# A change to a kernel

A Trainium2 kernel in raw Bass. Each change is traced through the code before it is run; then its result is given, and at the end why.

## The inputs

From the reference program:

~~~python
D_MODEL = 1024
BATCH = 1
SEQ = 512
DEPTH = 1
HEAD_DIM = 64
NSA_HEADS = 8
NSA_KV_GROUPS = 2
FOX_HEADS = 8
ROT_DIM = HEAD_DIM // 4
ROPE_THETA = 500000.0
CMP_BLOCK = 32
CMP_STRIDE = 16
SEL_BLOCK = 64
N_SEL = 8
WINDOW = 512
Q_BLOCK = 128
N_EXPERTS = 32
TOP_K = 4
D_FF = D_MODEL
SWIGLU_ALPHA = 1.702
SWIGLU_LIMIT = 7.0
MOE_BLOCK = 128
NORM_EPS = 1e-6
NEG = -1e30
FORCE_BONUS = 1e4
NSA_Q = NSA_HEADS * HEAD_DIM
NSA_KV = NSA_KV_GROUPS * HEAD_DIM
NSA_GATE = NSA_HEADS * 3
FOX_W = FOX_HEADS * HEAD_DIM
IN_SIZES = [NSA_Q, NSA_KV, NSA_KV, NSA_KV, NSA_KV, NSA_KV, NSA_KV, NSA_GATE, FOX_W, FOX_W, FOX_W, FOX_HEADS, D_MODEL, D_MODEL]
IN_COLS = sum(IN_SIZES)
IN_SPLITS = [int(v) for v in np.cumsum(IN_SIZES)[:-1]]
kernel_name = 'hybrid_nsa_fox_moe_block'
_drawn_inputs = setup_inputs
def setup_inputs(seed: int = 0) -> dict:
    key = jax.random.key(seed)
    ks = jax.random.split(key, 20)
    L, D, E, F = DEPTH, D_MODEL, N_EXPERTS, D_FF
    nrm = lambda k, shape: jax.random.normal(k, shape, jnp.float32)
    return {
        'x': nrm(ks[0], (BATCH, SEQ, D)),
        'positions': jax.random.randint(ks[1], (BATCH, 1), 0, 1024, jnp.int32) + jnp.arange(SEQ, dtype=jnp.int32)[None, :],
        'norm1_g': 1.0 + 0.02 * nrm(ks[2], (L, D)),
        'w_in': nrm(ks[3], (L, D, IN_COLS)) * D ** -0.5,
        'cmp_pos_emb': 0.1 * nrm(ks[4], (L, 2, CMP_BLOCK, HEAD_DIM)),
        'cmp_w1': nrm(ks[5], (L, 2, CMP_BLOCK * HEAD_DIM, HEAD_DIM)) * (CMP_BLOCK * HEAD_DIM) ** -0.5,
        'cmp_w2': nrm(ks[6], (L, 2, HEAD_DIM, HEAD_DIM)) * HEAD_DIM ** -0.5,
        'fox_f_bias': 2.0 + 0.5 * nrm(ks[7], (L, FOX_HEADS)),
        'w_proj_nsa': nrm(ks[8], (L, NSA_Q, D)) * NSA_Q ** -0.5,
        'w_proj_fox': nrm(ks[9], (L, FOX_W, D)) * FOX_W ** -0.5,
        'w_out': nrm(ks[10], (L, D, D)) * D ** -0.5,
        'norm2_g': 1.0 + 0.02 * nrm(ks[11], (L, D)),
        'router_w': nrm(ks[12], (L, D, E)) * D ** -0.5,
        'router_b': 0.01 * nrm(ks[13], (L, E)),
        'expert_w1': nrm(ks[14], (L, E, D, 2 * F)) * D ** -0.5,
        'expert_b1': 0.01 * nrm(ks[15], (L, E, 2 * F)),
        'expert_w2': nrm(ks[16], (L, E, F, D)) * F ** -0.5,
        'expert_b2': 0.01 * nrm(ks[17], (L, E, D)),
        'norm_f_g': 1.0 + 0.02 * nrm(ks[18], (D,)),
    }
def setup_inputs(seed=0):
    import zlib
    import numpy as np
    out = dict(_drawn_inputs(seed))
    spreads = {}
    factors = {'expert_b1': 8.0, 'expert_b2': 8.0, 'norm_f_g': 2.908}
    for name, (base, spread) in spreads.items():
        noise = np.random.default_rng([zlib.crc32(name.encode()), seed]).standard_normal(out[name].shape)
        drawn = base * np.exp(spread * noise) if base else spread * noise
        out[name] = __import__('jax').numpy.asarray(drawn.astype(out[name].dtype))
    for name, factor in factors.items():
        out[name] = (out[name] * factor).astype(out[name].dtype)
    return out
~~~

## The kernel

This version passes the check below. Parts that the changes do not touch are left out, as marked.

~~~python
from contextlib import ExitStack
import numpy as np
import concourse.bass as bass
from concourse import mybir
F32 = mybir.dt.float32
BF16 = mybir.dt.bfloat16
F16 = mybir.dt.float16
I32 = mybir.dt.int32
ALU = mybir.AluOpType
ACT = mybir.ActivationFunctionType
AX = mybir.AxisListType
P = 128
S = 512
D = 1024
NT = S // P
NK = D // P
DH = 64
NH = 8
G = 2
HPG = NH // G
CB, CS = 32, 16
NC = (S - CB) // CS + 1
ROT = DH // 4
E = 32
TOPK = 4
F = D
TG = 32
NG = 3
CAP = NG * TG
MAX_EXTRA = (TOPK * S - 1) // (CAP + 1)
NX = 24
# ... lines 32 to 37 stand in the diff
ALPHA, LIMIT = 1.702, 7.0
SIZES = [NH * DH] + [G * DH] * 6 + [NH * 3] + [NH * DH] * 3 + [NH, D, D]
(C_Q, C_KC, C_VC, C_KS, C_VS, C_KW, C_VW, C_GATE, C_FQ, C_FK, C_FV, C_FF, C_GN, C_GF) = [
    int(v) for v in np.cumsum([0] + SIZES[:-1])]
N_SMALL = C_FQ - C_KC + NH
N_VW = P + NH * 3 + NH
NCP = 32
P_OFF = {3: 0, 2: 512, 0: 896, 1: 1024}
P_LEN = 1280
PT_OFF = {0: 0, 1: 4, 3: 7, 2: 8}
# ... lines 48 to 54 left out
class Steps:
    def __init__(self, eng, sem):
        self.eng, self.sem, self.n, self.turn = eng, sem, 0, 0
# ... lines 58 to 69 left out
BANKS = 8
# ... lines 71 to 76 left out
class Fills:
    def __init__(self, start, names, i=0):
        self.bank = dict(names)
        self.at = {}
        self.per = {W0: 0, W1: 0}
        for n, b in names:
            self.at[n] = start[b] + self.per[b]
            self.per[b] += 1
        self.i = i
# ... lines 86 to 101 left out
def hybrid_block(nc, x, positions, norm1_g, w_in, cmp_pos_emb, cmp_w1, cmp_w2, fox_f_bias, w_proj_nsa,
                 w_proj_fox, w_out, norm2_g, router_w, router_b, expert_w1, expert_b1, expert_w2,
                 expert_b2, norm_f_g, rope_freqs, out):
    with ExitStack() as ctx:
        def sb(name, shape, dt=F32):
            return ctx.enter_context(nc.sbuf_tensor(name, shape, dt))
        def sem(name):
            return ctx.enter_context(nc.semaphore(name))
# ... lines 110 to 114 left out
        ring = sb("ring", [P, 12, 2048])
        stage = ring[:, 6:12, :].rearrange("p a b -> p (a b)")
        ring_f = ring[:, 0:6, :].rearrange("p a b -> p (a b)")
# ... lines 118 to 120 left out
        def staged(at, *dims):
            n = int(np.prod(dims))
            v = stage[:, at:at + n]
# ... lines 124 to 133 left out
        xs = sb("xs", [P, NT, D])
        hT = sb("hT", [P, NK, S])
        mixT = sb("mixT", [P, NK, S])
# ... lines 137 to 140 left out
        oT_nsa = sb("oT_nsa", [P, PAIRS, S])
        oT_fox = sb("oT_fox", [P, PAIRS, S])
        kT_sel_all = sb("kT_sel", [P, G, S])
        kT_win_all = sb("kT_win", [P, G, S])
        kT_sel, kT_win = kT_sel_all[:, 0, :], kT_win_all[:, 0, :]
# ... lines 146 to 152 stand in the diff
            w = P * (t + 1)
            if h == 0:
                return decay_hi[:, P_OFF[t]:P_OFF[t] + w]
            return decay_hi[:, P_LEN:P_LEN + w] if t == 1 else decay_lo[:, P_OFF[t]:P_OFF[t] + w]
        def causal(h, t):
            return mask[:, S - P * (t + 1):S]
        v_fox = sb("v_fox", [P, NT, P])
# ... lines 160 to 172 stand in the diff
        v_cmp = sb("v_cmp", [G * NCP, P])
        gates = sb("gates", [P, NH * 3, NT])
        g1 = sb("g1", [P, NK])
        f_bias = sb("f_bias", [P, NH])
        st = sb("st", [P, 64])
# ... lines 178 to 180 left out
        lf = sb("lf", [P, 3, NT, NH])
# ... lines 182 to 184 left out
        hid = pcT[:, 0:3 * G * NC].rearrange("p (m g c) -> p m g c", m=3, g=G)
        hbias = sb("hbias", [P, 1])
        freq = sb("freq", [P, 1])
        ang = oT_nsa[:, :, :]
        ps = ctx.enter_context(nc.psum_tensor("ps", [P, 8, 512], F32))
        o_bank = ps[:, O_BANK, :]
        def work(b):
            return ps[:, b, :]
        def scores(h, t):
            bank, at = {3: (3 * h, 0), 2: (3 * h + 1, 0), 0: (3 * h + 1, 384), 1: (SHARED, 2 * P * h)}[t]
            return ps[:, bank, at:at + P * (t + 1)]
        def turned_at(h, k):
            return ps[:, SHARED, 2 * P * h:2 * P * (h + 1)] if k == 2 else ps[:, 3 * h + k, :]
# ... lines 198 to 219 left out
        work_full = [sem("work_full%d" % b) for b in range(BANKS)]
        work_free = [sem("work_free%d" % b) for b in range(BANKS)]
# ... lines 222 to 280 left out
        earlier, ones = (v_win[:, n, :].bitcast(F16)[:, 0:P] for n in range(2))
# ... lines 282 to 294 left out
        row_of, row_pad = v_fox[0:CAP, 0, 0:2 * E].rearrange("p (v e) -> p v e", v=2), v_fox[0:CAP, 0, 2 * E:3 * E]
        gate_y = v_fox[:, 1, 0:2 * E].rearrange("p (n e) -> p n e", n=2)
        split = v_fox[0:CAP, 2, :].rearrange("p (e v) -> p e v", v=4)
        zero_sb = hT_f[0:CAP, 3 * D:4 * D]
# ... lines 299 to 305 left out
        xg_rows = [v[:, 0:NG * 256] for v in xg]
        xT_f = [v[:, 0:NG * 256] for v in halves(oTf_f)]
        gT_f = [v[:, 0:NG * 256] for v in halves(hT_f[:, 0:2048])]
        xT, gT = ([v.rearrange("p (g c m) -> p g c m", g=NG, c=NK) for v in w] for w in (xT_f, gT_f))
        yb = [v[:, 0:768] for v in halves(hT_f[:, 2048:4096])]
        gt_b, up_b, sg_b, act_b = (v[:, 0:NG * 256].rearrange("p (g n) -> p g n", g=NG) for v in halves(mix_f))
        def by_chunk(v):
            return v.rearrange("p (g m c) -> p g c m", g=NG, c=NK)
        pc_f = pc[:, :, :, :].rearrange("p t h c -> p (t h c)")
        idx_q = pc_f[:, 0:NG * E].bitcast(I32).rearrange("p (e g) -> p e g", g=NG)
        now_q = [pc_f[:, NG * (E + b):NG * (E + b + 1)].bitcast(I32) for b in range(2)]
        quarter_at = pc_f[:, 104:105]
        table_quarter = table_d.rearrange("a (q d) -> (a q) d", q=4)
# ... lines 319 to 325 stand in the diff
        def turned_x2(u, c, end):
            return ps[:, 5 if u == 2 * NT - 1 and c >= 2 else u, c * P:end * P]
        def routed(t, n):
            return ps[:, 2 * t, n * E:(n + 1) * E]
# ... lines 330 to 339 stand in the diff
        router_loaded = sem("router_loaded")
        mix_full = sem("mix_full")
        mix_sig = sem("mix_sig")
        mix_free = sem("mix_free")
# ... lines 344 to 354 left out
        gates_ready = sem("gates_ready")
        x2_stored = sem("x2_stored")
        pos_full = sem("pos_full")
        hot_ready = sem("hot_ready")
        table_full = sem("table_full")
        rows_ready = sem("rows_ready")
        parts_taken = sem("parts_taken")
        bias_hi = sem("bias_hi")
        bias_rest = sem("bias_rest")
        bias_ready = sem("bias_ready")
# ... lines 365 to 371 stand in the diff
        xg_loaded = [sem("xg_loaded%d" % b) for b in range(2)]
        xT_full = sem("xT_full")
        xg_taken = sem("xg_taken")
        count_taken = sem("count_taken")
        spread_full = sem("spread_full")
        xT_ready = sem("xT_ready")
        gt_ready = sem("gt_ready")
        hc_free = sem("hc_free")
# ... lines 380 to 389 left out
        ov_pe = sem("ov_pe")
# ... lines 391 to 399 left out
        glu_ready = sem("glu_ready")
# ... lines 401 to 404 left out
        b_up_ready = sem("b_up_ready")
        block = ctx.enter_context(nc.Block())
        @block.sync
        def _(sp):
            for t in range(NT):
                sp.dma_start(xs[:, t, :], x_v[:, t, :]).then_inc(rows_loaded[t], 16)
# ... lines 411 to 424 left out
            def load_q(i):
                for a in range(G):
                    sp.dma_start(w_q[:, :, a * DH:(a + 1) * DH],
                                 w_in_v[:, :, bass.ds(C_Q + a * HPG * DH + i * DH, DH)]).then_inc(w_q_loaded, 16)
            def load_gate(c, b):
                for n, at in enumerate((C_GN, C_GF)):
                    sp.dma_start(w_gate[b][n], w_in_v[:, :, bass.ds(at + P * c, P)]).then_inc(w_gate_loaded[b], 16)
# ... lines 432 to 451 left out
            def load_fox(j, part):
                at = (C_FQ, C_FK, C_FV)[part]
                sp.dma_start(w_fox[:, part, :, :], w_in_v[:, :, bass.ds(at + P * j, P)])\
                  .then_inc(w_fv_loaded if part == 2 else w_fqk_loaded, 16)
            def load_decay(j):
                for h in range(2):
                    sp.dma_start(decay_k[h], decay_d[1, bass.ds(2 * j + h, 1), :].partition_broadcast(P)).then_inc(decay_rows, 16)
# ... lines 459 to 476 left out
            with sp.Fori(0, PAIRS - 2) as j:
# ... lines 478 to 483 left out
            def load_mix(c, b):
                w, s = w_mix[b], w_mix_loaded[b]
                for a in range(G):
                    src = w_proj_nsa[0].rearrange("(a i d) n -> a d i n", a=G, d=DH)[a]
                    sp.dma_start(w["pn"][a * DH:(a + 1) * DH, :, :], src[:, :, bass.ds(P * c, P)]).then_inc(s, 16)
                src = w_proj_fox[0].rearrange("(k p) n -> p k n", p=P)
                sp.dma_start(w["pf"][:, :, :], src[:, :, bass.ds(P * c, P)]).then_inc(s, 16)
# ... lines 491 to 495 left out
            with sp.Fori(0, NK // 2 - 1) as i:
# ... lines 497 to 500 left out
            sp.dma_start(g2, norm2_g[0].rearrange("(c p) -> p c", p=P), allow_slow_non_contiguous=True)\
              .then_inc(router_loaded, 16)
            sp.dma_start(g2k, norm2_g[0].rearrange("(p c) -> p c", p=P)).then_inc(router_loaded, 16)
# ... lines 504 to 518 stand in the diff
            def store_x2(t):
# ... lines 520 to 561 stand in the diff
                        src = expert_w1[0].rearrange("e (p c) n -> e p c n", p=P)[bass.ds(e, 1), :, c, :]
                        sp.dma_start(ring[:, c, :], src.rearrange("e p n -> (e p) n")).then_inc(ov_w, 16)
                    for c in range(4):
                        src = expert_w2[0].rearrange("e (p s k) n -> e p s (k n)", p=P, k=2)[bass.ds(e, 1), :, c, :]
                        sp.dma_start(ring[:, NK + c, :], src.rearrange("e p n -> (e p) n")).then_inc(ov_w, 16)
# ... lines 567 to 577 left out
        def _(pool):
# ... lines 579 to 591 left out
            half = ROT // 2
# ... lines 593 to 607 left out
            for m, fill in ((cmp_neg, NEG), (cmp_one, 0.0)):
                pool.affine_select(out=m[:, :, :, :], in_=m[:, :, :, :], compare_op=ALU.is_ge, fill=fill, base=1 - CB,
                                   pattern=[[P, NT], [0, 2], [-CS, NCP]], channel_multiplier=1).then_inc(consts, 1)
# ... lines 611 to 613 left out
            def rope_part(src):
                pool.tensor_tensor(ropeT, src, rope_cos[:, :], ALU.mult).then_inc(pool_rope, 1)
# ... lines 616 to 624 left out
            def nsa(i, last):
                take(cmp_weighted, i + 1)
                pool.tensor_tensor(pc[:, :, :, :], pc[:, :, :, :], cmp_one[:, :, :, :], ALU.mult).then_inc(cmp_masked, 1)
# ... lines 628 to 677 left out
            for j in range(3):
                part = pick[E * j:E * (j + 1), :, :]
                pool.wait_ge(consts2, 5 + j)
                pool.affine_select(out=part, in_=part, compare_op=ALU.is_equal, fill=0.0, base=0,
                                   pattern=[[-1, E], [0, TG]], channel_multiplier=1).then_inc(consts2, 1)
# ... lines 683 to 691 left out
            def now_gather(e, b):
                at = idx_q[:, e, :] if isinstance(e, int) else idx_q[:, bass.ds(e, 1), :].rearrange("p a g -> p (a g)")
                pool.tensor_copy(now_q[b], at).then_inc(now_ready, 1)
# ... lines 695 to 709 left out
            def picked(to, e, b, signal):
                row = pick[:, e, :] if isinstance(e, int) else pick[:, bass.ds(e, 1), :].rearrange("p a m -> p (a m)")
                pool.tensor_copy(to[:, b, :], row).then_inc(signal, 1)
# ... lines 713 to 737 left out
            pool.wait_ge(x2_stored, 16 * (NT + 1))
# ... lines 739 to 774 left out
        def _(act):
            def evacuated(fills, name, ops):
                b, n = fills(name)
                act.wait_ge(work_full[b], n + 1)
                for out_ap, at, *scale in ops:
                    src = at(work(b))
# ... lines 781 to 783 left out
            for t in range(NT):
                act.wait_ge(rows_loaded[t], 16)
                act.activation(xn[:, t, :], xs[:, t, :], ACT.Square, accum_out=ss1[:, t:t + 1]).then_inc(squares, 1)
# ... lines 787 to 792 left out
            for k, name in enumerate(("kc", "vc")):
                b, n = pre(name)
                act.wait_ge(work_full[b], n + 1)
                for g in range(G):
                    src = work(b)[g * DH:(g + 1) * DH, :]
                    act.activation(kv_c[0:DH, k, g, :], src, ACT.Copy).then_inc(act_step, 1)
                    last = act.activation(kv_c[DH:P, k, g, 0:S - 1], src[:, 1:S], ACT.Copy)
                last.then_inc(work_free[b], 1)
                if k == 0:
                    act.wait_ge(angles, 1)
                    act.activation(rope_sin[:, :], ang[:, 0, :], ACT.Sin).then_inc(sines, 1)
                    act.activation(rope_cos[:, :], ang[:, 1, :], ACT.Sin).then_inc(sines, 1)
# ... lines 805 to 814 left out
            for k in range(2):
                b, n = pre("vw%d" % k)
                act.wait_ge(work_full[b], n + 1)
                src, tt = work(b)[:, 0:2 * N_VW].rearrange("p (t n) -> p t n", t=2), slice(2 * k, 2 * k + 2)
                act.activation(lf[:, 0, tt, :], src[:, :, N_VW - NH:], ACT.Copy).then_inc(act_step, 1)
                act.activation(v_win[:, tt, :], src[:, :, 0:P], ACT.Copy).then_inc(act_step, 1)
# ... lines 821 to 828 left out
            def take_gates(c):
                take_gate(pre, c, 0, "gn%d" % c)
                take_gate(pre, c, 1, "gf%d" % c)
# ... lines 832 to 870 left out
            def take_o(to, n, values):
                act.wait_ge(pT_free, values + 1)
                act.activation(to[:, n, :] if isinstance(n, int) else
                               to[:, bass.ds(n, 1), :].rearrange("p a s -> p (a s)"), o_bank, ACT.Copy).then_inc(o_free, 1)
# ... lines 875 to 913 left out
            def split_bias(c):
# ... lines 915 to 922 left out
                elif c == 5:
                    act.wait_ge(bias_hi, 4)
                    for n, cols in enumerate(b_cols):
                        act.activation(bias[E:2 * E, cols], b_mid[n], ACT.Copy).then_inc(bias_ready, 1)
                    for n, cols in enumerate(b_cols):
# ... lines 928 to 934 left out
            for u in range(2 * NT):
                t, n = u // 2, u % 2
                half = slice(n * 512, (n + 1) * 512)
                act.wait_ge(x2_ready, u + 1)
                act.activation(junk, xs[:, t, half], ACT.Square, accum_out=ss_half[:, u:u + 1]).then_inc(squares, 1)
# ... lines 940 to 943 left out
                if n:
                    act.wait_ge(rs2_ready, t + 1)
                    if t == NT - 1:
                        act.wait_ge(table_stored, 16 * NT)
                        act.wait_ge(x2_stored, 16 * NT)
                    act.activation(xn2[:, t, :], xs[:, t, :], ACT.Copy, scale=rs2[:, t:t + 1]).then_inc(x_normed, 1)
                    act.wait_ge(shifted, t + 1)
# ... lines 951 to 956 stand in the diff
                act.activation(sg_b, gt_b, ACT.Sigmoid, scale=ALPHA).then_inc(sg_ready, 1)
            def take_y(e, b, k):
                act.wait_ge(w2_used, 4 * e + 4)
                if not (isinstance(k, int) and k == 0):
                    act.wait_ge(y_stored[b], 32 * k)
                act.wait_ge(idx_ready, 6)
                for n, cols in enumerate((slice(0, 512), slice(512, 768))):
                    gate = gate_y[:, n, e:e + 1] if isinstance(e, int) else gate_y[:, n, bass.ds(e, 1)]
# ... lines 965 to 971 left out
            with act.Fori(0, (E - 4) // 2) as i:
# ... lines 973 to 983 left out
            with act.Fori(0, MAX_EXTRA) as o:
                with act.If(total > o):
                    for b in range(2):
                        act.wait_ge(y_stored[b], 32 * E // 2)
                    act.wait_ge(ov_pe, 5 * o + 4)
                    act.activation(b_up, ps[:, NG, :], ACT.Copy).then_inc(b_up_ready, 1)
                    act.wait_ge(ov_dve, 3 * o + 2)
                    act.activation(sg_b, gt_b, ACT.Sigmoid, scale=ALPHA).then_inc(ov_act, 1)
                    act.wait_ge(ov_pe, 5 * o + 5)
# ... lines 993 to 1011 left out
        def _(pe):
# ... lines 1013 to 1036 left out
            for name, at in (("kc", C_KC), ("vc", C_VC), ("ks", C_KS), ("kw", C_KW)):
# ... lines 1038 to 1040 left out
                matmuls(w, small(at, P), first_hT if name == "kc" else lambda c: hT[:, c, :], NK).then_inc(full, 1)
# ... lines 1042 to 1056 left out
            def swapped(fills, name, src):
                w, full = bank(fills, name)
                pe.sem_inc(pe_took, 1)
                pe.matmul(w, swap[:, :], src, start=True, stop=True).then_inc(full, 1)
# ... lines 1061 to 1106 left out
            def scored(u, q, k):
                for h, t in SCORE_ORDER:
                    rows = slice(DH * h, DH * (h + 1))
# ... lines 1110 to 1122 left out
            def valued(u, v, first, last):
                for n, kt in enumerate((0, 1, 3, 2)):
# ... lines 1125 to 1128 left out
                    at = PT_OFF[kt] * P
# ... lines 1130 to 1133 left out
            for b in range(BANKS):
                pe.wait_ge(work_free[b], (len(PRE) - b + BANKS - 1) // BANKS)
# ... lines 1136 to 1147 left out
            def part_q(fills, loaded, first, end):
                if first == 0:
                    pe.wait_ge(w_q_loaded, loaded)
# ... lines 1151 to 1282 left out
            def fill_table(t, part):
# ... lines 1284 to 1294 left out
                ins.then_inc(table_full, 1)
            def fill_gates():
                pe.wait_ge(gates_ready, NT)
                pe.matmul(late_of(0, E).rearrange("p e v -> p (e v)"), one_hot[:, 0, :], no_value[:, 0:3 * E], start=True, stop=False,
                          skip_group_check=True)
                for e in range(E):
                    ins = pe.matmul(late_of(e, e + 1)[:, 0, :], one_hot[:, e, :], value[:, NT - 1, e, 1:4],
                                    start=False, stop=True, skip_group_check=True)
                ins.then_inc(table_full, 1)
# ... lines 1304 to 1325 left out
            def keep_clock(n):
                for _ in range(n):
                    pe.matmul(ps[:, 3, 0:NK * E // 2], ident[:, :], w_r[:, 0:NK // 2, :].rearrange("p c e -> p (c e)"),
# ... lines 1329 to 1341 left out
            def turned_x(b):
                every = xg[b][0:CAP, :].rearrange("a (m c) -> a c m", c=NK)
                for n in range(2):
                    for c in range(4):
                        ins = pe.transpose(ps[:, 6 + n, c * CAP:(c + 1) * CAP], every[:, 4 * n + c, :], ident[0:CAP, 0:CAP])
# ... lines 1347 to 1351 left out
            def spread_slots():
                for g in range(NG):
                    for q in range(4):
                        ins = pe.matmul(ps[TG * q:TG * q + TG, 4, 256 + g * E:256 + (g + 1) * E],
                                        ident[0:CAP, TG * g:TG * g + TG], split[:, :, 0], start=True, stop=True,
                                        tile_position=(0, TG * q))
# ... lines 1358 to 1364 stand in the diff
                              tile_position=(0, TG * j))
                for c in range(NK):
# ... lines 1367 to 1376 stand in the diff
                              start=True, stop=False, tile_position=(0, TG * q))
                for q in range(4):
                    pe.matmul(ps[TG * q:TG * q + TG, 5, 0:256], pick_down[:, b, :], bias[:, 2 * F + q * 256:2 * F + (q + 1) * 256],
# ... lines 1380 to 1437 stand in the diff
            with pe.Fori(0, MAX_EXTRA) as o:
                with pe.If(total > o):
                    e = pe.value_load(extra[0:1, bass.ds(o, 1)], min_val=0, max_val=E - 1)
                    pe.wait_ge(ov_hot, o + 1)
                    for t in range(NT):
                        ins = pe.matmul(ps[0:CAP, 4, 0:4], one_hot[:, t, :], value[:, t, bass.ds(e, 1), :].rearrange("p a v -> p (a v)"),
                                        start=(t == 0), stop=(t == NT - 1))
                    ins.then_inc(ov_pe, 1)
                    pe.wait_ge(ov_now, 6 * o + 2)
                    spread_rows(4, 4, 2, ov_row[0:CAP, 0:2]).then_inc(ov_pe, 1)
                    pe.wait_ge(ov_xg, 16 * o + 16)
                    *_, ins = turned_x(0)
                    ins.then_inc(ov_pe, 1)
# ... lines 1451 to 1459 stand in the diff
            step = Steps(dve, dve_step)
            def take(semaphore, value):
                dve.wait_ge(semaphore, value)
                dve.sem_inc(dve_took, 1)
            def mean_square(to, ss, eps):
                return dve.tensor_scalar(to, ss, 1.0 / D, eps, ALU.mult, ALU.add)
# ... lines 1466 to 1469 left out
            for t in range(NT):
# ... lines 1471 to 1477 left out
                dve.tensor_scalar(xn[:, t, :], xs[:, t, :], rs, None, ALU.mult).then_inc(x_normed, 1)
# ... lines 1479 to 1488 left out
            for k, shift in enumerate((0.0, 0.25)):
# ... lines 1490 to 1509 left out
            def rope(fills, name, dst):
                b, n = fills(name)
                dve.wait_ge(work_full[b], n + 1)
                dve.tensor_tensor(dst, work(b), rope_sin[:, :], ALU.mult).then_inc(work_free[b], 1)
# ... lines 1514 to 1549 left out
            for g in range(G):
                rows, cols = slice(DH * g, DH * (g + 1)), slice(NCP * g, NCP * g + NC)
# ... lines 1552 to 1555 left out
            for g in range(G):
                rows, cols = slice(NCP * g, NCP * g + NC), slice(DH * g, DH * (g + 1))
# ... lines 1558 to 1599 left out
            def take_pT(u):
# ... lines 1601 to 1605 left out
                dve.tensor_copy(pT[:, :, 2 * S:P_LEN], ps[:, SHARED, :].rearrange("p (h c) -> p h c", h=2)).then_inc(pT_ready, 1)
# ... lines 1607 to 1612 left out
            def nsa(i, last):
# ... lines 1614 to 1636 left out
                dve.tensor_copy(pcT[0:2 * NCP, :], work(b)[0:2 * NCP, :]).then_inc(work_free[b], 1)
# ... lines 1638 to 1677 left out
            for c in range(NK):
# ... lines 1679 to 1681 left out
                dve.tensor_tensor(gate_sig[b], gate_sig[b], ps[:, 4 * b + 2:4 * b + 4, :], ALU.mult).then_inc(mix_free, 1)
# ... lines 1683 to 1688 left out
            def add_x(u):
# ... lines 1690 to 1692 left out
                dve.tensor_tensor(sl, sl, ps[:, u, :], ALU.add).then_inc(x2_ready, 1)
# ... lines 1694 to 1739 left out
            def mark(t, part):
                first, end = HOT_PARTS[part] if t == NT - 1 else (0, E)
                wide = [P, end - first, CAP]
                dve.tensor_tensor(one_hot[:, first:end, :], slot_no.unsqueeze(1).broadcast_to(wide),
                                  placed_at[:, t, first:end].unsqueeze(2).broadcast_to(wide), ALU.is_equal).then_inc(hot_ready, 1)
            def take_first():
                dve.wait_ge(table_full, NT)
                dve.tensor_scalar(idx_x[0:CAP, 0:1], table_of(0, 1)[:, :, 0], -1.0, float(S), ALU.mult, ALU.add).then_inc(idx_ready, 1)
# ... lines 1748 to 1757 left out
            def take_parts():
                dve.wait_ge(table_full, NT + 2)
# ... lines 1760 to 1762 left out
            def take_gates():
                dve.wait_ge(table_full, NT + 3)
                step.link(dve.tensor_tensor(split[:, :, 1:4], split[:, :, 1:4], late_of(0, E), ALU.add))
                for ins in valid_row(row_of[:, 0, :], split[:, :, 0], row_pad):
                    step.link(ins)
                for n, ins in enumerate(joined(row_of[:, 1, :], [split[:, :, v] for v in range(1, 4)])):
                    if n:
                        ins.then_inc(rows_ready, 1)
                    else:
                        step.link(ins)
            add_x(0)
            add_x(1)
            for t in range(NT):
# ... lines 1776 to 1788 left out
                if t:
                    dve.wait_ge(table_full, t)
# ... lines 1791 to 1803 left out
            def after_first():
                dve.wait_ge(table_full, NT + 4)
                at = [ps[:, 4, E * n:E * (n + 1)] for n in range(4)]
                slot_rows(idx_half, idx_quarter, at[0], at[2], idx_ready)
                for n in range(2):
                    dve.tensor_copy(gate_y[:, n, :], at[2 * n + 1]).then_inc(idx_ready, 1)
            def count_extra():
# ... lines 1811 to 1816 left out
                wide = [P, NX, E]
                step.link(dve.tensor_tensor(ov[0], cum.unsqueeze(1).broadcast_to(wide),
                                            ov_o.unsqueeze(2).broadcast_to(wide), ALU.is_le))
                step.link(dve.tensor_tensor(ov[1], ov[0], many.unsqueeze(1).broadcast_to(wide), ALU.mult))
# ... lines 1821 to 1823 left out
                step.link(dve.tensor_scalar(ov_s, ov_s, float(CAP), float(CAP), ALU.mult, ALU.add))
                step.link(dve.tensor_copy(extra[:, 0:NX], ov_e[0:1, :]))
                dve.tensor_copy(extra[:, NX:NX + 1], cum[0:1, E - 1:E]).then_inc(extra_ready, 1)
            def scaled(b, n, signal):
                dve.tensor_tensor(xT[b][:, :, 4 * n:4 * n + 4, :].rearrange("p g c m -> p c g m"),
                                  ps[:, 6 + n, 0:4 * CAP].rearrange("p (c g m) -> p c g m", c=4, g=NG),
                                  g2k[:, 4 * n:4 * n + 4].unsqueeze(2).unsqueeze(3).broadcast_to([P, 4, NG, TG]),
# ... lines 1831 to 1835 left out
            def take_x(e, b, landed):
                dve.wait_ge(xg_loaded[b], landed)
                dve.transpose(xT[b], by_chunk(xg_rows[b])).then_inc(xg_taken, 1)
                dve.wait_ge(xg_taken, e)
                dve.tensor_tensor(xT[b], xT[b], g2k.unsqueeze(1).unsqueeze(3).broadcast_to([P, NG, NK, TG]), ALU.mult)\
# ... lines 1841 to 1843 left out
            def biased(to, half, n):
                return dve.tensor_tensor(to, half, b_up[:, 256 * n:256 * n + 256].unsqueeze(1).broadcast_to([P, NG, 256]), ALU.add)
            def clip_gate():
                return dve.tensor_scalar(gt_b, gt_b, LIMIT, None, ALU.min)
            def clip_up():
                return dve.tensor_scalar(up_b, up_b, LIMIT, -LIMIT, ALU.min, ALU.max)
# ... lines 1850 to 1859 stand in the diff
                dve.sem_inc(hc_free, 1)
                if landed is not None:
                    take_x(e + 1, 1 - b, landed)
                dve.wait_ge(sg_ready, e + 1)
                dve.tensor_tensor(sg_b, sg_b, gt_b, ALU.mult).then_inc(glu_ready, 1)
                dve.wait_ge(glu_ready, 4 * e + 4)
                dve.scalar_tensor_tensor(act_b, up_b, 1.0, sg_b, ALU.add, ALU.mult).then_inc(act_ready, 1)
                dve.wait_ge(act_ready, e + 1)
                turn_act(b).then_inc(gT_ready, 1)
            gather = 16 * NG
            take_first_x()
            weigh(NT - 1)
            take_quarters()
            count_extra()
            take_x(1, 1, gather)
            expert(0, 0, None)
            take_gates()
            after_first()
            with dve.Fori(0, E // 2 - 1) as i:
                expert(2 * i + 1, 1, gather * i + gather + 16)
                expert(2 * i + 2, 0, gather * i + 2 * gather)
            expert(E - 1, 1, None)
            total = dve.value_load(extra[0:1, NX:NX + 1], min_val=0, max_val=MAX_EXTRA)
            dve.wait_ge(gT_ready, E)
            with dve.Fori(0, MAX_EXTRA) as o:
                with dve.If(total > o):
# ... lines 1886 to 1888 left out
                    e = dve.value_load(extra[0:1, bass.ds(o, 1)], min_val=0, max_val=E - 1)
                    dve.tensor_scalar(ov_at, placed_at[:, :, bass.ds(e, 1)].rearrange("p t a -> p (t a)"),
                                      ov_s[:, bass.ds(o, 1)], None, ALU.subtract).then_inc(ov_part, 1)
                    dve.wait_ge(ov_part, 13 * o + 1)
                    dve.tensor_tensor(one_hot[:, 0:NT, :], slot_no.unsqueeze(1).broadcast_to([P, NT, CAP]),
                                      ov_at.unsqueeze(2).broadcast_to([P, NT, CAP]), ALU.is_equal).then_inc(ov_hot, 1)
                    dve.wait_ge(ov_pe, 5 * o + 1)
                    dve.tensor_scalar(now_x[0][0:CAP, :], ps[0:CAP, 4, 0:1], -1.0, float(S), ALU.mult, ALU.add).then_inc(ov_now, 1)
                    dve.tensor_copy(ov_split[0:CAP, :], ps[0:CAP, 4, 0:4]).then_inc(ov_part, 1)
                    dve.wait_ge(ov_part, 13 * o + 2)
                    for n, ins in enumerate(valid_row(ov_row[0:CAP, 0:1], ov_split[0:CAP, 0:1], ov_pad[0:CAP, 0:1])):
                        ins.then_inc(ov_part, 1)
                        dve.wait_ge(ov_part, 13 * o + 3 + n)
                    for n, ins in enumerate(joined(ov_row[0:CAP, 1:2], [ov_split[0:CAP, v:v + 1] for v in range(1, 4)])):
# ... lines 1903 to 1905 left out
                    dve.wait_ge(ov_pe, 5 * o + 2)
                    slot_rows(now_half[0], now_quarter[0], ps[:, 4, 4:5], ps[:, 4, 6:7], ov_now)
                    for n in range(2):
                        dve.tensor_copy(now_gate[:, n:n + 1], ps[:, 4, 5 + 2 * n:6 + 2 * n]).then_inc(ov_now, 1)
                    dve.wait_ge(ov_pe, 5 * o + 3)
                    for n in range(2):
                        scaled(0, n, ov_part)
                    dve.wait_ge(ov_part, 13 * o + 7)
# ... lines 1914 to 1920 stand in the diff
                    clip_up().then_inc(ov_part, 1)
                    dve.wait_ge(ov_part, 13 * o + 11)
                    dve.sem_inc(ov_dve, 1)
                    dve.wait_ge(ov_act, 2 * o + 3)
                    dve.tensor_tensor(sg_b, sg_b, gt_b, ALU.mult).then_inc(ov_part, 1)
                    dve.wait_ge(ov_part, 13 * o + 12)
                    dve.scalar_tensor_tensor(act_b, up_b, 1.0, sg_b, ALU.add, ALU.mult).then_inc(ov_part, 1)
# ... lines 1928 to 1973 left out
~~~

## The check

Each version is built for the chip and then run in the instruction-level simulator with its race detector on. The run must end, and the outputs must be finite and agree with the reference within bounds. A version can fail by a data race, a semaphore race, a deadlock, NaN or inf, wrong values, a read of memory that it has not written, or a refusal by the build. The simulator fills memory that was never written with NaN and refuses most reads of bytes that still belong to an earlier tile.

## Change 1, to the kernel above

~~~diff
--- before.py
+++ after.py
@@ -32,6 +32,7 @@
 EPS = 1e-6
 UNPLACED = 1024.0
 PIECE = 2048.0
+SLOTS = 8
 HOT_PARTS = ((0, 4), (4, 16), (16, E))
 NEG = -1e30
 SCALE = DH ** -0.5
@@ -146,7 +147,8 @@
         decay_k = [kT_sel_all[:, 1, :], kT_win_all[:, 1, :]]
         v_sel = sb("v_sel", [P, NT, P])
         v_win = sb("v_win", [P, NT, P])
-        qk = sb("qk", [P, 4, S])
+        x0 = sb("x0", [P, 4096])
+        qk = x0[:, 0:4 * S].rearrange("p (a s) -> p a s", a=4)
         q_plain, q_rope, q_fox, k_fox = (qk[:, n, :] for n in range(4))
         decay_lo, decay_hi = qk[:, 0:2, :].rearrange("p a s -> p (a s)"), mix_f[:, 2 * P_LEN:]
         def decay_of(h, t):
@@ -160,13 +162,12 @@
         pT = sb("pT", [P, 2, P_LEN])
         pT_f = pT[:, :, :].rearrange("p a b -> p (a b)")
         kv_c = pT_f[:, 0:4 * S].rearrange("p (k g s) -> p k g s", k=2, g=G)
-        pcT = sb("pcT", [P, S])
+        pcT = x0[:, 6 * S:7 * S]
         pc = sb("pc", [P, NT, 2, NCP])
         mask = sb("mask", [P, S])
         cmp_neg = sb("cmp_neg", [P, NT, 2, NCP])
-        cmp_one = sb("cmp_one", [P, NT, 2, NCP])
-        rope_cos = sb("rope_cos", [P, S])
-        rope_sin = sb("rope_sin", [P, S])
+        cmp_one = x0[:, 7 * S:7 * S + NT * 2 * NCP].rearrange("p (t h c) -> p t h c", t=NT, h=2)
+        rope_cos, rope_sin = (x0[:, n * S:(n + 1) * S] for n in (4, 5))
         ident = sb("ident", [P, P])
         swap = sb("swap", [P, P])
         kT_cmp = sb("kT_cmp", [P, G * NCP])
@@ -319,7 +320,8 @@
         y_in = [ring[:, 2 * t:2 * t + 2, :].rearrange("p a b -> p (a b)").rearrange("p (k d) -> p k d", k=TOPK)
                 for t in range(NT)]
         gf_b = xs[:, 0, :]
-        hc_g, hc_u = ps[:, 0:NG, 0:256], ps[:, 0:NG, 256:512]
+        HC, HC_FIRST = 0, BANKS - NG
+        hc_g, hc_u = ([ps[:, at:at + NG, 256 * n:256 * n + 256] for at in (HC, HC_FIRST)] for n in range(2))
         y_ps = ps[:, 4:6, :].rearrange("p a b -> p (a b)")[:, 0:768]
         x2_half = x2_d.rearrange("a (h d) -> (a h) d", h=2)
         x2_quarter = x2_d.rearrange("a (h d) -> (a h) d", h=4)
@@ -330,10 +332,27 @@
         def table_of(e, end):
             return ps[0:CAP, 0 if end <= HOT_PARTS[0][1] else 1, 4 * e:4 * end].rearrange("p (e v) -> p e v", v=4)
         def late_of(e, end):
-            return ps[0:CAP, 5, 3 * e:3 * end].rearrange("p (e v) -> p e v", v=3)
+            return ps[0:CAP, 4, 384 + 3 * e:384 + 3 * end].rearrange("p (e v) -> p e v", v=3)
         b_up = mask[:, :]
-        def up_slab(c, j):
-            return ring[:, c, :].rearrange("p (n j m) -> p n j m", n=2, j=4)[:, :, j, :]
+        xs_f = xs[:, :, :].rearrange("p t d -> p (t d)")
+        def pair_slot(k):
+            if k < 6:
+                return ring[:, 2 * k:2 * k + 2, :].rearrange("p c n -> p (c n)")
+            return xs_f if k == 6 else x0[:, :]
+        def slab(k, h):
+            return pair_slot(k)[:, 2048 * h:2048 * h + 2048]
+        def up_slab(k, h, j):
+            return slab(k, h).rearrange("p (n j m) -> p n j m", n=2, j=4)[:, :, j, :]
+        class Order:
+            def __init__(self, i, r):
+                self.i, self.r = i, r
+            def w1(self, u):
+                return Fill(self.i, 6 * self.r - 2 + u if self.r else u)
+            def w2(self, u):
+                return Fill(self.i, 6 * self.r + 8 + u if self.r < E - 1 else 6 * self.r + 4 + u)
+        class Fill:
+            def __init__(self, i, at):
+                self.slot, self.landed = at % SLOTS, 48 * i + 16 * (at // SLOTS + 1)
         w_mix_loaded = [sem("w_mix_loaded%d" % b) for b in range(2)]
         w_o_loaded = sem("w_o_loaded")
         b_loaded = sem("b_loaded")
@@ -365,7 +384,7 @@
         consts2 = sem("consts2")
         table_stored = sem("table_stored")
         idx_ready = sem("idx_ready")
-        slabs_loaded = [sem("slabs_loaded%d" % b) for b in range(6)]
+        slabs_loaded = [sem("slabs_loaded%d" % b) for b in range(SLOTS)]
         w1_used = sem("w1_used")
         w2_used = sem("w2_used")
         now_ready = sem("now_ready")
@@ -504,15 +523,14 @@
             sp.dma_start(r_bias, router_b[0:1, :].partition_broadcast(P)).then_inc(router_loaded, 16)
             sp.dma_start(table_d[S:S + 1, :], zero_sb[0:1, :]).then_inc(table_stored, 16)
             sp.dma_start(x2_d[S + 1:, :], zero_sb).then_inc(x2_stored, 16)
-            def load_pair(e, u):
-                if u < NK // 2:
-                    src = expert_w1[0].rearrange("e (p u c) n -> e p u (c n)", p=P, c=2)
-                else:
-                    src = expert_w2[0].rearrange("e (p u c) n -> e p u (c n)", p=P, c=4)
-                at = u % (NK // 2)
-                src = src[bass.ds(e, 1), :, at, :] if not isinstance(e, int) else src[e:e + 1, :, at, :]
-                sp.dma_start(ring[:, 2 * u:2 * u + 2, :].rearrange("p c n -> p (c n)"), src.rearrange("e p n -> (e p) n"))\
-                  .then_inc(slabs_loaded[u], 16)
+            def load_w1_pair(e, u, k):
+                src = expert_w1[0].rearrange("e (p u c) n -> e p u (c n)", p=P, c=2)
+                src = src[bass.ds(e, 1), :, u, :] if not isinstance(e, int) else src[e:e + 1, :, u, :]
+                sp.dma_start(pair_slot(k), src.rearrange("e p n -> (e p) n")).then_inc(slabs_loaded[k], 16)
+            def load_w2_pair(e, u, k):
+                src = expert_w2[0].rearrange("e (p u c) n -> e p u (c n)", p=P, c=4)
+                src = src[bass.ds(e, 1), :, u, :] if not isinstance(e, int) else src[e:e + 1, :, u, :]
+                sp.dma_start(pair_slot(k), src.rearrange("e p n -> (e p) n")).then_inc(slabs_loaded[k], 16)
             def store_table(t):
                 sp.wait_ge(x_normed, NT + t + 1)
                 sp.dma_start(table_d[t * P:(t + 1) * P, :], xn2[:, t, :]).then_inc(table_stored, 16)
@@ -520,42 +538,60 @@
                 sp.wait_ge(x2_ready, 2 * t + 2)
                 sp.dma_start(x2_d[1 + t * P:1 + (t + 1) * P, :], xs[:, t, :]).then_inc(x2_stored, 16)
             sp.wait_ge(bias_ready, 4)
-            load_pair(0, 0)
+            load_w1_pair(0, 0, 0)
             sp.wait_ge(mix_sig, NK)
             for u in range(1, 3):
-                load_pair(0, u)
+                load_w1_pair(0, u, u)
             sp.wait_ge(mix_full, NK)
-            load_pair(0, 3)
+            load_w1_pair(0, 3, 3)
             for t in range(NT - 1):
                 store_x2(t)
                 store_table(t)
             sp.wait_ge(out_full, 2 * NT)
+            load_w1_pair(1, 0, 4)
             store_table(NT - 1)
             sp.wait_ge(xg_loaded[0], 16)
             store_x2(NT - 1)
-            for u in range(NK // 2, 6):
-                load_pair(0, u)
-            def load_w1(e):
-                for u in range(NK // 2):
-                    sp.wait_ge(w1_used, NK * (e - 1) + 2 * u + 2)
-                    load_pair(e, u)
-            def load_w2(e):
+            load_w1_pair(1, 1, 5)
+            sp.wait_ge(x2_stored, 16 * (NT + 1))
+            load_w1_pair(1, 2, 6)
+            sp.wait_ge(table_full, NT + 3)
+            load_w1_pair(1, 3, 7)
+            def load_w2(e, order):
                 for u in range(2):
-                    sp.wait_ge(w2_used, 4 * (e - 1) + 2 * u + 2)
-                    load_pair(e, NK // 2 + u)
-            load_w1(1)
-            with sp.Fori(1, E - 1) as e:
-                load_w1(e + 1)
-                load_w2(e)
-            load_w2(E - 1)
-            sp.wait_ge(x2_stored, 16 * (NT + 1))
+                    if order.r == E - 1:
+                        sp.wait_ge(w2_used, 4 * (e - 2) + 2 * u + 2)
+                    elif isinstance(e, int) and e == 0:
+                        sp.wait_ge(w1_used, 2 * u + 2)
+                    else:
+                        sp.wait_ge(w1_used, NK * e + 2 * (u + 2) + 2)
+                    load_w2_pair(e, u, order.w2(u).slot)
+            def load_w1(e, order):
+                for u in range(4):
+                    if u >= 2:
+                        sp.wait_ge(w1_used, NK * (e - 1) + 2 * (u - 2) + 2)
+                    elif isinstance(e, int) and e == 2:
+                        sp.wait_ge(w1_used, 2 * (u + 2) + 2)
+                    else:
+                        sp.wait_ge(w2_used, 4 * (e - 3) + 2 * u + 2)
+                    load_w1_pair(e, u, order.w1(u).slot)
+            load_w2(0, Order(0, 0))
+            load_w1(2, Order(0, 2))
+            load_w2(1, Order(0, 1))
+            with sp.Fori(0, (E - 4) // 4) as i:
+                for r in range(3, 7):
+                    load_w1(4 * i + r, Order(i, r))
+                    load_w2(4 * i + r - 1, Order(i, r - 1))
+            load_w1(E - 1, Order(0, E - 1))
+            load_w2(E - 2, Order(0, E - 2))
+            load_w2(E - 1, Order(0, E - 1))
+            sp.wait_ge(w2_used, 4 * E)
             sp.dma_start(gf_b, norm_f_g.unsqueeze(0).partition_broadcast(P)).then_inc(pos_loaded, 16)
             sp.wait_ge(extra_ready, 1)
             total = sp.value_load(extra[0:1, NX:NX + 1], min_val=0, max_val=MAX_EXTRA)
             with sp.Fori(0, MAX_EXTRA) as o:
                 with sp.If(total > o):
                     e = sp.value_load(extra[0:1, bass.ds(o, 1)], min_val=0, max_val=E - 1)
-                    sp.wait_ge(w2_used, 4 * E)
                     sp.wait_ge(ov_act, 2 * o + 2)
                     sp.sem_inc(sp_took, 1)
                     for c in range(NK):
@@ -951,6 +987,8 @@
                     act.activation(expd[:, t, :], expd[:, t, :], ACT.Exp).then_inc(expd_ready, 1)
             def take_b_up(e):
                 act.wait_ge(w1_used, NK * e + 1)
+                if isinstance(e, int) and e == 1:
+                    act.wait_ge(hc_free, 1)
                 act.activation(b_up, ps[:, NG, :], ACT.Copy).then_inc(b_up_ready, 1)
             def sigmoid(e):
                 act.wait_ge(gt_ready, e + 1)
@@ -1358,7 +1396,7 @@
                 ins.then_inc(spread_full, 1)
             def wide(c):
                 return c.rearrange("p (n m) -> p n m", n=2)
-            def up(b, loaded, used):
+            def up(b, slots, loaded, used, hc=HC):
                 for j in range(4):
                     cols = bias[:, 0:2 * F].rearrange("p (n j m) -> p n j m", n=2, j=4)[:, :, j, :]
                     pe.matmul(wide(ps[TG * j:TG * j + TG, NG, :]), pick_up[:, b, :], cols, start=True, stop=True,
@@ -1367,10 +1405,11 @@
                     loaded(c)
                     for g in range(NG):
                         for j in range(4):
-                            ins = pe.matmul(wide(ps[TG * j:TG * j + TG, g, :]), xT[b][:, g, c, :], up_slab(c, j),
+                            ins = pe.matmul(wide(ps[TG * j:TG * j + TG, hc + g, :]), xT[b][:, g, c, :],
+                                            up_slab(slots[c // 2], c % 2, j),
                                             start=(c == 0), stop=(c == NK - 1), tile_position=(0, TG * j))
                     used(c, ins)
-            def down(b, loaded, used):
+            def down(b, slots, loaded, used):
                 for q in range(4):
                     n = q % 2
                     pe.matmul(ps[TG * q:TG * q + TG, 4, :], pick_down[:, b, :], bias[:, 2 * F + n * 512:2 * F + (n + 1) * 512],
@@ -1380,58 +1419,67 @@
                               start=True, stop=False, tile_position=(0, TG * q))
                 for c in range(NK):
                     j, h = c // 2, c % 2
+                    rows = slab(slots[j // 2], j % 2)
                     if h == 0:
                         loaded(j)
                     for q in range(4):
                         at = h * D + (q % 2) * 512
                         pe.matmul(ps[TG * q:TG * q + TG, 4, :], gT[b][:, q // 2, c, :],
-                                  ring[:, NK + j, at:at + 512], start=False, stop=(c == NK - 1), tile_position=(0, TG * q))
+                                  rows[:, at:at + 512], start=False, stop=(c == NK - 1), tile_position=(0, TG * q))
                     for q in range(4):
                         at = h * D + q * 256
                         ins = pe.matmul(ps[TG * q:TG * q + TG, 5, 0:256], gT[b][:, 2, c, :],
-                                        ring[:, NK + j, at:at + 256], start=False, stop=(c == NK - 1),
+                                        rows[:, at:at + 256], start=False, stop=(c == NK - 1),
                                         tile_position=(0, TG * q))
                     if h:
                         used(j, ins)
-            def expert(e, b, before):
+            def expert(e, b, before, order):
+                fills = [order.w1(u) for u in range(4)]
                 pe.wait_ge(xT_ready, e + 2)
-                if before:
+                if isinstance(e, int) and e == 1:
+                    pe.wait_ge(b_up_ready, 1)
+                elif before:
                     pe.wait_ge(hc_free, e)
                 pe.wait_ge(pick_up_ready, e + 1)
                 def used(c, ins):
                     ins.then_inc(w1_used, 1)
                     if isinstance(e, int) and e == 0 and c == 0:
                         spread_slots()
+                    if isinstance(e, int) and e == 0 and c == 2:
+                        fill_gates()
                     if isinstance(e, int) and e == 1 and c == NK // 2:
                         pe.wait_ge(rows_ready, 1)
                         spread_rows(4, 0, 2 * E, row_of.rearrange("p v e -> p (v e)")).then_inc(table_full, 1)
                 if not before:
                     pe.wait_ge(parts_taken, 1)
-                up(b, lambda c: pe.wait_ge(slabs_loaded[c // 2], 16 * e + 16) if c % 2 == 0 else None, used)
+                def loaded(c):
+                    if c % 2 == 0:
+                        pe.wait_ge(slabs_loaded[fills[c // 2].slot], fills[c // 2].landed)
+                up(b, [f.slot for f in fills], loaded, used, HC if before else HC_FIRST)
                 if before:
-                    second(e - 1, 1 - b)
-                else:
-                    fill_gates()
-            def second(e, b):
+                    second(e - 1, 1 - b, Order(order.i, order.r - 1))
+            def second(e, b, order):
+                fills = [order.w2(u) for u in range(2)]
+                def loaded(j):
+                    if j % 2 == 0:
+                        pe.wait_ge(slabs_loaded[fills[j // 2].slot], fills[j // 2].landed)
                 pe.wait_ge(gT_ready, e + 1)
                 if not (isinstance(e, int) and e == 0):
                     pe.wait_ge(y_ready, e)
                 else:
                     pe.wait_ge(idx_ready, 6)
                 pe.wait_ge(pick_down_ready, e + 1)
-                down(b, lambda s: pe.wait_ge(slabs_loaded[(NK + s) // 2], 16 * e + 16) if s % 2 == 0 else None,
-                     lambda s, ins: ins.then_inc(w2_used, 1))
+                down(b, [f.slot for f in fills], loaded, lambda j, ins: ins.then_inc(w2_used, 1))
             pe.wait_ge(count_taken, 1)
             turn_first_x()
             keep_clock(2)
-            expert(0, 0, False)
-            expert(1, 1, True)
-            expert(2, 0, True)
-            with pe.Fori(0, (E - 4) // 2) as i:
-                expert(2 * i + 3, 1, True)
-                expert(2 * i + 4, 0, True)
-            expert(E - 1, 1, True)
-            second(E - 1, 1)
+            for e in range(3):
+                expert(e, e % 2, e > 0, Order(0, e))
+            with pe.Fori(0, (E - 4) // 4) as i:
+                for r in range(3, 7):
+                    expert(4 * i + r, r % 2, True, Order(i, r))
+            expert(E - 1, 1, True, Order(0, E - 1))
+            second(E - 1, 1, Order(0, E - 1))
             pe.wait_ge(extra_ready, 1)
             pe.wait_ge(y_ready, E)
             total = pe.value_load(extra[0:1, NX:NX + 1], min_val=0, max_val=MAX_EXTRA)
@@ -1451,9 +1499,9 @@
                     pe.wait_ge(ov_pick, 2 * o + 2)
                     pe.wait_ge(ov_dve, 3 * o + 1)
                     pe.wait_ge(ov_w, 192 * o + 192)
-                    up(0, lambda c: None, lambda c, ins: ins.then_inc(ov_pe, 1) if c == NK - 1 else None)
+                    up(0, range(4), lambda c: None, lambda c, ins: ins.then_inc(ov_pe, 1) if c == NK - 1 else None)
                     pe.wait_ge(ov_dve, 3 * o + 3)
-                    down(0, lambda s: None, lambda s, ins: ins.then_inc(ov_pe, 1) if s == 3 else None)
+                    down(0, (4, 5), lambda s: None, lambda s, ins: ins.then_inc(ov_pe, 1) if s == 3 else None)
                     pe.wait_ge(ov_act, 2 * o + 4)
         @block.vector
         def _(dve):
@@ -1850,10 +1898,11 @@
             def expert(e, b, landed):
                 dve.wait_ge(w1_used, NK * e + NK)
                 dve.wait_ge(b_up_ready, e + 1)
-                biased(gt_b, hc_g, 0).then_inc(glu_ready, 1)
+                hc = 1 if isinstance(e, int) and e == 0 else 0
+                biased(gt_b, hc_g[hc], 0).then_inc(glu_ready, 1)
                 dve.wait_ge(glu_ready, 4 * e + 1)
                 clip_gate().then_inc(gt_ready, 1)
-                biased(up_b, hc_u, 1).then_inc(glu_ready, 1)
+                biased(up_b, hc_u[hc], 1).then_inc(glu_ready, 1)
                 dve.wait_ge(glu_ready, 4 * e + 2)
                 clip_up().then_inc(glu_ready, 1)
                 dve.wait_ge(glu_ready, 4 * e + 3)
@@ -1914,7 +1963,7 @@
                     dve.sem_inc(ov_dve, 1)
                     dve.wait_ge(ov_pe, 5 * o + 4)
                     dve.wait_ge(b_up_ready, E + o + 1)
-                    for n, (to, half) in enumerate(((gt_b, hc_g), (up_b, hc_u))):
+                    for n, (to, half) in enumerate(((gt_b, hc_g[0]), (up_b, hc_u[0]))):
                         biased(to, half, n).then_inc(ov_part, 1)
                     dve.wait_ge(ov_part, 13 * o + 9)
                     clip_gate().then_inc(ov_part, 1)
~~~

### Trace

1. Hunks in order.
- `SLOTS = 8`: a constant.
- New SBUF tensor `x0` [P, 4096], holding `qk`, `pcT`, `cmp_one`, `rope_cos` and `rope_sin` as views.
- `hc_g`, `hc_u` become pairs: banks 0-2, or banks 5-7 (`HC_FIRST = BANKS - NG` = 5).
- `late_of` moves from bank 5 to bank 4, columns 384-479.
- `pair_slot`, `slab`, `up_slab`, `Order` and `Fill`: eight slots of 4096 floats; slot 6 is `xs`, slot 7 is `x0`.
- `slabs_loaded` grows from 6 to 8 semaphores.
- Sync queue: new load order and waits; the `w2_used` wait moves ahead of the `gf_b` load.
- ACT `take_b_up(1)` gains a wait on `hc_free`.
- PE: `up`, `down`, `expert` and `second` take slots; `fill_gates` moves into the up phase of expert 0.
- DVE: expert 0 reads the second half-column pair.

2. Views of `x0`. `qk` covers 0-2047, `rope_cos` 2048-2559, `rope_sin` 2560-3071, `pcT` 3072-3583, `cmp_one` 3584-3839 (4*2*32 = 256). They are disjoint and end below 4096. Old bytes: 8192+2048+1024+4096 = 15360; new 16384; growth 1 KiB per partition. `hid` needs 3*2*31 = 186 columns of `pcT`, which fits. The rearranged views keep the dimensions used by `qk[:, n, :]` and `cmp_one[:, :, :, :]`.

3. Fill numbers. `w1(r)` is 0-3 for r=0, else 6r-2+u. `w2(r)` is 6r+8+u, and 6r+4+u for r=31.
- w1(0): 0-3. w1(1): 4-7. w2(0): 8,9. w1(2): 10-13. w2(1): 14,15. w1(3): 16-19. w2(2): 20,21.
- End: w1(31): 184-187. w2(30): 188,189. w2(31): 190,191.
There are 192 fills, 24 per slot, matching the issue order on the sync queue. Four experts make 24 fills, three rounds, so `48 * i` is right and slots repeat per trip. The loop has 7 trips; r=6 at i=6 is e=30, and the rest is written outside.

4. Is a slot overwritten too early? Fill n replaces n-8.
- w2(0) replaces w1(0) pairs 0,1; `w1_used` 2 and 4 close it.
- w1(2) u=0,1 replaces w1(0) pairs 2,3: waits 6 and 8. u=2,3 replaces w1(1) pairs 0,1: 10 and 12.
- w2(1) replaces w1(1) pairs 2,3: 14 and 16.
- Middle, e=17: w1 fills 100-103. Fills 92,93 were w2(14), waits `w2_used` 58 and 60; 94,95 were w1(16) pairs 0,1, waits `w1_used` 130 and 132. Both match.
- w2(31) replaces 182,183 = w2(29): `w2_used` 118 and 120. Correct.
Each reuse waits on a matmul that itself waited for the preceding landing, so two DMAs never share one slot semaphore in flight. The Trainium skill's DMA page warns about that sharing; it does not arise here.

5. Does the sync order deadlock? PE runs up(0), up(1), down(0), up(2), down(1), up(3). w1(3) u=0 needs down(0), which needs w2(0), already issued. w2(2) needs up(2), whose fills 10-13 are issued. w1(4) u=0 needs down(1), which needs 14,15. Each wait depends only on earlier sync issues. The starting wait on `table_full` NT+3 comes from `fill_gates` at c=2 of expert 0, using fills 0-3 only. `gates_ready` NT is apparently supplied by `weigh(NT-1)`, ahead of DVE `expert(0, ...)`, so no cycle shows.

6. Slot 6, `xs`. Who still reads it? `store_table(NT-1)` waited on the last `x_normed`, behind which the squares lie, and `x2_stored` 16*(NT+1) covers the last store. `gf_b` returns to `xs[:, 0, :]` after `w2_used` 4*E, past fill 190, the last in slot 6. The extra experts also load the ring only after this wait, so removing it from the loop loses nothing.

7. Slots 4, 5 and 7. Pair 4 is now written after `out_full`, earlier than before, and `x0` after `table_full` NT+3. Late aliases in the ring and in `qk` lie in lines left out. The printed attention views are all consumed before the output products; no printed line contradicts these loads.

8. Banks 5-7 for expert 0. `turn_first_x` is left out; if it follows `turned_x` it fills banks 6 and 7, which `scaled` reads, and `xT_ready` 2 precedes up(0). Bank 5 no longer carries `late_of`. down(0) writes bank 5 after `gT_ready` 1, which follows the DVE reads. Closed.

9. Expert 1 waits `b_up_ready` 1 instead of `hc_free` 1. It writes banks 0-3. Bank 3 was copied by ACT; the table banks are covered by `parts_taken`. DVE still reads banks 5-7, which are separate. Would ACT overwrite SBUF `b_up` under DVE? `act.wait_ge(hc_free, 1)` closes that, given that the call passes the int 1, a call left out. Expert 2 waits `hc_free` 2, after DVE has read banks 0-2.

10. Bank 4. `spread_slots` writes columns 256-351, `late_of` 384-479: disjoint. The start flag of `fill_gates` clears bits, not data, and the spread results are already complete products. Its 32 later matmuls add on the columns set by its own first one. `spread_rows` writes columns from 0 after `rows_ready`, which follows the DVE read of `late_of`; down(0) waits `idx_ready` 6. Could DVE be reading the spread result while `fill_gates` writes the bank? The PSUM page says different engines collide within one bank and quadrant even at other addresses. The reader of `spread_full` is not printed; `take_quarters()` after `weigh(NT-1)` is the likely one. `fill_gates` prints no wait on it beyond `gates_ready`. Two chunks, 24 matmuls, separate the write from the spread signal, so a simultaneous access looks unlikely but is not excluded.

11. Extra experts: `up(0, range(4))` reads ring slabs 0-7 and `down(0, (4, 5))` slabs 8-11, as loaded by `ov_w`; the DVE uses index 0, banks 0-2. Consistent.

12. Weighing: slot arithmetic, landing counts and half-column banks all close. The riskiest access is `late_of` in bank 4 next to the spread result, held apart only by `gates_ready` and matmul distance; hidden aliases of `x0` come second. No certain fault follows from the printed lines. The forecast is a pass, with a bank conflict as the main alternative.

Verdict before the run: it passes the check (chance of passing: 60 in 100).

### Result

The version failed with a data race.

~~~text
PsumBankConflict: PSUM bank conflict (core 0): PE WRITE(ps) and the earlier DVE READ(ps) both use PSUM bank 4, partitions 0-31, and nothing orders them: the earlier instruction is DVE instruction #613 and engine PE is only synchronized with DVE instructions through #612.
Prior Instruction I-5994 : DVE TensorScalarPtr wait:S[spread_full]>=1 out=[dt.int32@pc_set:[[256, 128], [1, 3], [3, 32]]] in=[dt.float32@ps_set+2304:[[4096, 128], [1, 96]], -4, dt.float32@pc_set+104:[[256, 128], [1, 1]]] op0=AluOpType.mult reverse0=False op1=AluOpType.add reverse1=False apply_transpose=False is_tensor_scalar_addr=False is_scalar_tensor_tensor=False is_tensor_tensor_scan=False negate_second_output=False  update:S[idx_ready]++1
Current Instruction I-3221 :  PE Matmult wait:S[gates_ready]>=4 out=[dt.float32@ps_set+2432:[[4096, 96], [1, 96]]] in=[dt.float16@kT_win_set+1792:[[2048, 128], [1, 96]], dt.float16@x0_set:[[8192, 128], [1, 96]]] start_tensor_calc=True stop_tensor_calc=False tile_size=(128, 128) tile_position=(0, 0) 
~~~

## Trying a fix

Step 10 found this: `fill_gates` (I-3221, `ps`+2432, columns 384-479) writes bank 4 while DVE #613 reads `ps`+2304 after `spread_full`; `gates_ready` orders PE only through #612. #613 likely makes `idx_ready` 2, the wait needed. The message also shows an operand in `x0`, likely `one_hot`; its late DVE rewrite needs `w2_used` 4*E.

~~~diff
--- before.py
+++ after.py
@@ -1334,4 +1334,5 @@
             def fill_gates():
                 pe.wait_ge(gates_ready, NT)
+                pe.wait_ge(idx_ready, 2)
                 pe.matmul(late_of(0, E).rearrange("p e v -> p (e v)"), one_hot[:, 0, :], no_value[:, 0:3 * E], start=True, stop=False,
                           skip_group_check=True)
@@ -1931,4 +1932,5 @@
             total = dve.value_load(extra[0:1, NX:NX + 1], min_val=0, max_val=MAX_EXTRA)
             dve.wait_ge(gT_ready, E)
+            dve.wait_ge(w2_used, 4 * E)
             with dve.Fori(0, MAX_EXTRA) as o:
                 with dve.If(total > o):
~~~

`take_first` gives `idx_ready` 1, the spread reader likely 2, and `after_first` the last four of 6. The reader needs only `spread_full`, issued at c=0, so waiting at c=2 makes no cycle, and later counts follow `table_full` NT+4. The late DVE wait depends on down(31), which needs nothing that DVE does after it. The risks are a different count in the left-out lines and a hidden alias of `x0` or the ring. Chance of passing: 77 in 100.

The patched version passed the check.

The run confirms that both waits together pass the check; the patched version was not run on a chip. The `idx_ready` wait cures the fault, its count resting on left-out lines. It gives up the freedom of PE to run `fill_gates` and the later chunks of expert 0 before that read. Running `take_quarters()` before `weigh(NT - 1)` would likely order the pair too. The `w2_used` wait guesses at `one_hot` in `x0`, was not tested alone, and may be more order than needed.

## Why change 1 failed

The deciding rule is on the Trainium skill's PSUM page and in the message: engines are kept apart by bank and quadrant, not by address, so disjoint columns do not separate them.

Before the change, `late_of` lay in bank 5, outside the spread's bank, and that protected the lines.

A chip can be harmed: a TensorE write meeting a VectorE read there raises `PSUM_COLLISION`, and such reads mostly return wrong data.

The trace in hindsight. Step 10 found the pair, the bank and the likely reader, then let it go: "a simultaneous access looks unlikely but is not excluded". It rested on "Two chunks, 24 matmuls". The count is right (two chunks of 3*4), but distance on the PE queue orders nothing on DVE, and the check fails on a missing order, not on an observed overlap.

The printed code gave enough to expect this, though the bodies of `weigh` and `take_quarters` are left out. `weigh(NT - 1)` precedes `take_quarters()`, so if they hold the signal and the read, a wait on `gates_ready` cannot cover that later read. The only other printed PE wait between `spread_slots()` and `fill_gates()` is the one on `slabs_loaded` at `c == 2`, which a weight load raises, not DVE.

Step 12 then called bank 4 "held apart only by `gates_ready` and matmul distance" and still forecast a pass; neither holds it apart. Its second worry, hidden aliases of `x0`, was not what failed. The patched version keeps the same `x0` views, but it adds a wait for the overflow experts, so its pass does not show whether that place was safe without the wait. The fill numbers of steps 3 and 4 and the byte sum of step 2 recount correctly.

To carry over. When a PSUM result is moved into a bank that holds another result, find the other engine's last access, read or write, to that bank on the 32-partition quadrants that the new write touches, and require, before the new TensorE write, a wait for a semaphore count that can be reached only at or after the completion of that access. Disjoint columns, and matmuls in between, are no substitute.
